# A change to a kernel

A Trainium2 kernel in Tile. Each change is traced through the code before it is run; then its result is given, and at the end why.

## The inputs

From the reference program:

~~~python
D_MODEL = 1024
BATCH = 1
SEQ = 256
DEPTH = 2
GRID_W = 64
CTX_LEN = 256
N_MIXERS = 3
RMS_EPS = 1e-6
ADA_CHUNKS = 6
D_RNN = D_MODEL
RG_BLOCK_W = 256
RG_BLOCKS = D_RNN // RG_BLOCK_W
CONV_WIDTH = 4
CONV_PAD = (2, 1)
LRU_C = 8.0
NA_HEAD_DIM = 64
NA_HEADS = D_MODEL // NA_HEAD_DIM
NA_ROWS_MAX = 8
NA_COLS = 16
FT_GROUPS = 4
FT_GROUP_W = D_MODEL // FT_GROUPS
D_FF = 7 * D_MODEL // 2
N_EXPERTS = 8
TOP_K = 2
kernel_name = "hybrid_rglru_natten_fnet_moe_dit"
_drawn_inputs = setup_inputs
def setup_inputs(seed: int = 0) -> dict:
    key = jax.random.key(seed)
    ks = jax.random.split(key, 32)
    (n_a, n_b, n_c), n_dense, n_moe = _layer_counts(DEPTH)
    d = D_MODEL
    def nrm(k, shape, s):
        return jax.random.normal(k, shape, jnp.float32) * s
    u = jax.random.uniform(ks[11], (n_a, 2, D_RNN), jnp.float32, 0.9, 0.999)
    a0 = u ** (1.0 / LRU_C)
    rg_lambda = jnp.log(a0) - jnp.log1p(-a0)
    return {
        "x": nrm(ks[0], (BATCH, SEQ, d), 1.0),
        "c": nrm(ks[1], (BATCH, d), 1.0),
        "ctx": nrm(ks[2], (BATCH, CTX_LEN, d), 1.0),
        "c_ctx": nrm(ks[3], (d,), 1.0),
        "ada_w": nrm(ks[4], (DEPTH, d, ADA_CHUNKS * d), 0.5 * d ** -0.5),
        "ada_b": nrm(ks[5], (DEPTH, ADA_CHUNKS * d), 0.02),
        "norm_g": 1.0 + nrm(ks[6], (DEPTH, 2, d), 0.1),
        "rg_w_in": nrm(ks[7], (n_a, d, 2 * D_RNN), d ** -0.5),
        "rg_conv_w": nrm(ks[8], (n_a, CONV_WIDTH, D_RNN), CONV_WIDTH ** -0.5),
        "rg_conv_b": nrm(ks[9], (n_a, D_RNN), 0.02),
        "rg_wa": nrm(ks[10], (n_a, 2, RG_BLOCKS, RG_BLOCK_W, RG_BLOCK_W), RG_BLOCK_W ** -0.5),
        "rg_ba": nrm(ks[12], (n_a, 2, D_RNN), 0.02),
        "rg_wi": nrm(ks[13], (n_a, 2, RG_BLOCKS, RG_BLOCK_W, RG_BLOCK_W), RG_BLOCK_W ** -0.5),
        "rg_bi": nrm(ks[14], (n_a, 2, D_RNN), 0.02),
        "rg_lambda": rg_lambda,
        "rg_w_out": nrm(ks[15], (n_a, D_RNN, d), D_RNN ** -0.5),
        "na_w_qkv": nrm(ks[16], (n_b, d, 3 * d), d ** -0.5),
        "na_q_g": 1.0 + nrm(ks[17], (n_b, NA_HEAD_DIM), 0.1),
        "na_k_g": 1.0 + nrm(ks[18], (n_b, NA_HEAD_DIM), 0.1),
        "na_rpb": nrm(ks[19], (n_b, NA_HEADS, 2 * NA_ROWS_MAX - 1, 2 * NA_COLS - 1), 0.1),
        "na_w_o": nrm(ks[20], (n_b, d, d), d ** -0.5),
        "ft_w_out": nrm(ks[21], (n_c, d, d), d ** -0.5),
        "ffn_w_gu": nrm(ks[22], (n_dense, d, 2 * D_FF), d ** -0.5),
        "ffn_w_down": nrm(ks[23], (n_dense, D_FF, d), D_FF ** -0.5),
        "moe_router": nrm(ks[24], (n_moe, d, N_EXPERTS), d ** -0.5),
        "moe_w_gu": nrm(ks[25], (n_moe, N_EXPERTS, d, 2 * D_FF), d ** -0.5),
        "moe_w_down": nrm(ks[26], (n_moe, N_EXPERTS, D_FF, d), D_FF ** -0.5),
    }
def setup_inputs(seed=0):
    import zlib
    import numpy as np
    out = dict(_drawn_inputs(seed))
    spreads = {}
    factors = {'rg_ba': 8.0, 'rg_bi': 8.0, 'na_q_g': 8.0, 'na_k_g': 8.0, 'na_rpb': 28.758}
    for name, (base, spread) in spreads.items():
        noise = np.random.default_rng([zlib.crc32(name.encode()), seed]).standard_normal(out[name].shape)
        drawn = base * np.exp(spread * noise) if base else spread * noise
        out[name] = jnp.asarray(drawn.astype(out[name].dtype))
    for name, factor in factors.items():
        out[name] = (out[name] * factor).astype(out[name].dtype)
    return out
~~~

## The kernel

This version passes the check below. Parts that the changes do not touch are left out, as marked.

~~~python
from contextlib import ExitStack
from functools import partial
import numpy as np
import concourse.bass as bass
import concourse.tile as tile
from concourse import bacc as _bacc
from concourse import mybir
from concourse.bass import ds
from concourse.bass_utils import run_bass_kernel_spmd
F32 = mybir.dt.float32
F32R = mybir.dt.float32r
I32 = mybir.dt.int32
AF = mybir.ActivationFunctionType
OP = mybir.AluOpType
AX = mybir.AxisListType
PSUM = bass.MemoryType.PSUM
P = 128
D = 1024
KT = D // P
T = 256
NT = 2 * T
FF = 3584
FT = FF // P
NE = 8
HEADS = 16
EPS = 1e-6
BIG = 4096.0
C_ADAB, C_G, C_CW, C_CB, C_BA, C_BI, C_LAM, C_QG, C_KG, C_EPS = 0, 96, 128, 160, 168, 184, 200, 216, 217, 218
C_SEL2, C_SEL8 = 219, 223
C_LT = 231
C_SLOT = C_LT + 64
NCOL = C_SLOT + 4
MIXER = (
    "gz.0. conv.5. gz.1. ada.0. in.6. in.7. ada.1. conv.1. gelu.0. conv.2. gelu.1. conv.0. ada.2. "
    "conv.4. decay.0. conv.6. gate.0. gate.2. conv.7. gate.1. sig.0. gate.3. coef.0. sig.2. ada.3. ada.4. "
    "w.0.pd coef.2. one.2. conv.3. sig.1. ada.5. sig.3. ada.6. one.0. coef.1. gz.2. sqrt.2. ada.7. x.0. sqrt.0. "
    "scan.0.d coef.3. gz.3. x.2. gate.4. one.3. gate.6. gate.5. gelu.2. w.5.ap one.1. sqrt.3. sqrt.1. gelu.3. "
    "gate.7. ada.8. gz.4. scan.3.d gz.5. sig.5. sig.4. scan.2.d sig.6. sig.7. coef.5. gate.8. "
    "scan.1.d coef.6. gate.9. gated.0.add coef.7. gate.10. gate.11. gated.1.ppd x.1. coef.4. one.5. gelu.5. one.7. gelu.4. "
    "ada.9. one.4. sqrt.5. one.6. sqrt.6. scan.5.d sqrt.7. scan.7.p scan.6.d sqrt.4. sig.9. sig.10. sig.8. "
    "scan.4.d sig.11. coef.11. coef.10. ada.10. gated.2.ppd gated.3.apd ada.11. coef.9. one.10. one.11. coef.8. one.9. "
    "sqrt.10. sqrt.11. gate.12. one.8. gate.14. sqrt.9. sqrt.8. gate.13. gate.15. scan.11.d sig.15. sig.12. w.8.pd sig.14. "
    "scan.9.p sig.13. scan.8.p scan.10.p coef.12. gated.5.pdd gated.4.ppd w.9.ad gz.6. coef.14. mod.1. gz.7. coef.13. "
    "one.14. one.12. coef.15. po.0. one.13. gelu.6. x.5. one.15. sqrt.12. sqrt.13. po.1. sqrt.14. scan.12.d po.2. scan.14.d "
    "mod.0. po.3. sqrt.15. po.4. w.10.ad scan.13.p po.5. gelu.7. scan.15.p x.7. gated.6.adp gated.7.adp x.4. x.6. po.6. "
    "w.1.pd po.7. x.3.")
# ... lines 47 to 53 stand in the diff
def ADAS(i):
    return (i > 0) + (i == 27)
class Cut:
    def __init__(self, parts):
        self.parts = parts
    def __getitem__(self, at):
        o = at[1].start or 0
        return self.parts[o // 512][:, o % 512:at[1].stop - o // 512 * 512]
class Weights:
    def __init__(self, nc, raw, hi, plan, q, split):
        self.nc, self.raw, self.hi, self.plan, self.q, self.split = nc, list(raw), hi, plan, q, split
        self.i = self.dma = self.spl = 0
        self.t, self.whole = {}, []
        self.spare = [self.raw.pop(0)]
        self.end = self.fine = len(plan)
    def _dma(self):
        while self.raw and self.dma < self.end:
            key, src, width, split = self.plan[self.dma]
            pool = self.raw.pop(0)
            r = pool.tile([P, 2048], F32, name="raw", tag="w")
            if self.dma:
                self.q.dma_start(r[:, :width], src)
            else:
                self.first_halves = [(r[:, h:h + width // 2], src[:, h:h + width // 2]) for h in (0, width // 2)]
            self.t[self.dma] = [r, None, None, pool]
            self.dma += 1
# ... lines 80 to 83 left out
    def _split(self, n):
        self._dma()
        while self.spl < min(n, self.dma):
            key, src, width, split = self.plan[self.spl]
            if split:
                t = self.t[self.spl]
                if split == "cut":
                    t[1], t[2] = (Cut([self.part("w", F32R) for _ in range(4)]) for _ in range(2))
                    for j in range(0, 2048, 512):
                        s = slice(j, j + 512)
                        self.nc.scalar.activation(t[1][:, s], t[0][:, s], AF.Copy)
                        self.nc.vector.tensor_tensor(t[2][:, s], t[0][:, s], t[1][:, s].bitcast(F32), op=OP.subtract)
                    self.raw.append(t[3])
# ... lines 97 to 103 left out
    def in_two(self, how=None, lazy=False):
# ... lines 105 to 108 left out
        hi = self.hi.tile([P, 2048], F32R, name="whi", tag="w")
        pool = self.spare.pop(0)
        lo = pool.tile([P, 2048], F32R, name="wlo", tag="w")
        pieces = 2 if self.spl >= self.fine else 1
        cuts = [slice(i * width // pieces, (i + 1) * width // pieces) for i in range(pieces)]
        def high(part=None):
            for s in cuts if part is None else cuts[part:part + 1]:
                if how and how[0] == "p":
                    self.nc.gpsimd.tensor_scalar(hi[:, s], t[0][:, s], 1.0, 0.0, op0=OP.mult, op1=OP.add)
                else:
                    self.nc.scalar.activation(hi[:, s], t[0][:, s], AF.Copy)
        eng = self.nc.gpsimd if split == "pool" or how and how[1] == "p" else self.nc.vector
        def rest(part=None):
            for s in cuts if part is None else cuts[part:part + 1]:
                eng.tensor_tensor(lo[:, s], t[0][:, s], hi[:, s].bitcast(F32), op=OP.subtract)
            if part == 0:
                return
            self.spare.append(t[3])
            t[1:] = hi, lo, pool
# ... lines 128 to 143 left out
    def get(self, key, hold=False):
# ... lines 145 to 156 left out
        r, hi, lo, pool = self.t.pop(i)
        w = self.plan[i][2]
        if self.plan[i][3] == "cut":
            return hi, lo
        if self.plan[i][3]:
            self.raw.append(pool)
            return hi[:, :w], lo[:, :w]
# ... lines 164 to 167 left out
class Tiles:
# ... lines 169 to 171 left out
        self.t, self.held = {}, []
# ... lines 173 to 179 left out
    def get(self, key):
        assert self.plan[self.i][0] == key and self.i < self.dma, (self.i, self.dma)
        r, pool = self.t.pop(self.i)
        self.held.append(pool)
# ... lines 184 to 187 left out
        self.held = []
        self.load()
def build(tc, a, out):
    nc = tc.nc
    MIXER_STEPS = []
    for step in MIXER.split():
        what, n, how = step.split(".")
        MIXER_STEPS.append((what, int(n), how))
    with tc.tile_pool(name="k", bufs=1) as kp, \
            tc.tile_pool(name="hi", bufs=2) as hip, \
            tc.tile_pool(name="sm", bufs=4) as sp, tc.tile_pool(name="xp", bufs=4) as xp, tc.tile_pool(name="xq", bufs=1) as xq, tc.tile_pool(name="ps", bufs=8, space=PSUM) as pp, ExitStack() as steady, ExitStack() as stack:
        wp = [steady.enter_context(tc.tile_pool(name=f"w{i}", bufs=1)) for i in range(NW)]
        up = stack.enter_context(tc.tile_pool(name="u", bufs=NU))
        def X(name, dt=F32):
# ... lines 202 to 204 left out
        def X8(name, k, pool=xq, dt=F32):
            if k < 4:
                return X(name, dt)
# ... lines 208 to 210 left out
            t[1] -= 1
            if not t[1]:
                del eights[name]
            return t[0][:, (k - 4) * 512:(k - 3) * 512]
        def U(name, dt=F32):
            nonlocal up
            t = up.tile([P, 512], dt, name=name, tag="u")
            return t
        def PS(name):
            t = pp.tile([P, 512], F32, name=name, tag="p")
            return t
        def small(name, shape, dt=F32):
            t = sp.tile(shape, dt, name=name)
            return t
        act, tt, stt, ts = nc.scalar.activation, nc.vector.tensor_tensor, nc.vector.scalar_tensor_tensor, nc.vector.tensor_scalar
        mm = nc.tensor.matmul
        def mm3(ps, wl, wr, first, last):
            (lh, ll), (rh, rl) = wl, wr
            mm(ps, lhsT=lh, rhs=rh, start=first, stop=False)
            mm(ps, lhsT=lh, rhs=rl, start=False, stop=False)
            mm(ps, lhsT=ll, rhs=rh, start=False, stop=last)
        def pool_copy(out, x):
            return nc.gpsimd.tensor_scalar(out, x, 1.0, 0.0, op0=OP.mult, op1=OP.add)
        def split_lo(lo, x, hi):
            tt(lo, x, hi.bitcast(F32), op=OP.subtract)
        cols = kp.tile([P, NCOL], F32, name="cols")
# ... lines 237 to 243 stand in the diff
        zp = [kp.tile([P, 2, T + 4], F32, name=f"zp{i}", tag=f"s{i}") for i in range(2)]
        def col(i, n=1):
            return cols[:, i:i + n]
        plan = []
        def add(key, src, width=2048, split=True):
            plan.append((key, src, width, split))
        for q in range(4):
            add("xz", a["w_xz"][q], 1536)
        for what, n, how in MIXER_STEPS:
            if what == "in" and n == 6:
                add("xz", a["w_xzb"])
            elif what == "ada":
                add("ada0c", a["ada0c"][n], split=False)
            elif what == "gate" and n % 4 == 0:
                add(what, a["w_gate"][n // 4], split=False)
            elif what == "gz" and n % 2 == 0:
                add(what, a["w_gz"][n // 2])
        for i in range(4):
            add("wout", a["w_out"][i])
        order = []
        for q in range(4):
            for i in range(7):
                order.append(("up", 7 * q + i))
                if i == 0 and q:
                    order.append(("down", q - 1))
        order.append(("down", 3))
        left = list(range(28))
        for what, i in order:
            if what == "up":
# ... lines 273 to 276 left out
                for _ in range(ADAS(i)):
# ... lines 278 to 295 left out
        W.part, W.after = U, M
# ... lines 297 to 299 left out
        for k in range(KT):
            t = X8("x", k)
            nc.sync.dma_start(t, a["xT"][:, k])
            x.append(t)
# ... lines 304 to 309 left out
        for k in range(KT):
            adas.append([U("ada") for _ in range(4)])
# ... lines 312 to 322 left out
        nc.vector.memset(cz, 0.0)
        def warm(n):
            ps = PS("warm")
            for _ in range(n):
                mm(ps[:, :P], lhsT=zp[0][:, 0, :P], rhs=zp[0][:, 1, :P], start=True, stop=True)
        warm(32)
        adab = col(C_ADAB, 96).rearrange("p (l c f) -> p l c f", l=2, c=6)
        def ada_dve(raw, l, c, f, vs):
            for v in vs:
                acc = small("acc", [P, 1])
                scr = U("scr")
                nc.vector.tensor_tensor_reduce(scr, raw[:, :512], scb[:, v, :512], 1.0, adab[:, l, c, f:f + 1],
                                               op0=OP.mult, op1=OP.add, accum_out=acc)
                scr = U("scr")
                nc.vector.tensor_tensor_reduce(scr, raw[:, 512:], scb[:, v, 512:], 1.0, acc,
                                               op0=OP.mult, op1=OP.add, accum_out=mod[:, l, c, f, v:v + 1])
        def set_A(n, f0, f1, vs=slice(0, 2)):
# ... lines 340 to 342 left out
            stt(A[:, n, f0:f1, vs], mod[:, l, 3 * i + 1, f0:f1, vs], 1.0, g, op0=OP.add, op1=OP.mult)
        class Norm:
# ... lines 345 to 348 left out
            def _cut(self, xk, vs):
                if len(vs) == 2:
                    return [(slice(0, NT), xk)]
                v = vs[0]
                return [(HALF[v], xk if xk.shape[-1] == T else xk[:, HALF[v]])]
            def add(self, k, xk, vs=None):
                vs = vs or self.vs
                sq = self.sum if k == 0 and self.sum is not None else U("sq")
                for h, xv in self._cut(xk, vs):
                    act(sq[:, h], xv, AF.Square)
                t = slice(vs[0] * T, (vs[-1] + 1) * T)
# ... lines 360 to 363 left out
            def finish(self, s=None, vs=None):
                self.factors(s, vs)
                if s is None:
                    self.turned(vs)
            def factors(self, s=None, vs=None):
                vs = vs or self.vs
                self.s = s = s if s is not None else self.s if self.s is not None else small("std", [P, 4])
                ps = PS("ss")
                b = slice(2 * vs[0], 2 * vs[-1] + 2)
                for i in range(b.start, b.stop):
                    mm(ps[:, i:i + 1], lhsT=self.sum[:, i * P:(i + 1) * P], rhs=ones[:, 0:1], start=True, stop=True)
                act(s[:, b], ps[:, b], AF.Sqrt, scale=1.0 / D, bias=col(C_EPS))
                nc.vector.reciprocal(s[:, b], s[:, b])
            def turned(self, vs=None):
                vs = vs or self.vs
                self.r = self.r if self.r is not None else PS("rstd")
                for i in range(2 * vs[0], 2 * vs[-1] + 2):
                    nc.tensor.transpose(self.r[:, i * P:(i + 1) * P], self.s[:, i:i + 1].to_broadcast([P, P]), ident)
            def start(self, k, xk, vs=None):
                if k not in self.h:
                    self.h[k] = U("hhi", F32R), U("hlo", F32R)
                hi, xr = self.h[k][0], U("xr")
                vs = vs or self.vs
                for v in vs:
                    h = HALF[v]
                    xv = xk[v] if isinstance(xk, tuple) else xk[:, h]
                    stt(xr[:, h], xv, A[:, self.n, k, v:v + 1], self.r[:, h], op0=OP.mult, op1=OP.mult)
                    act(hi[:, h], xr[:, h], AF.Identity, bias=mod[:, self.l, 3 * self.i, k, v:v + 1])
                return k, xr, vs
            def end(self, started):
                k, xr, vs = started
                hi, lo = self.h[k]
                for v in vs:
                    h = HALF[v]
                    stt(lo[:, h], xr[:, h], mod[:, self.l, 3 * self.i, k, v:v + 1], hi[:, h].bitcast(F32), op0=OP.add, op1=OP.subtract)
        HALF = [slice(0, T), slice(T, NT)]
        def boundary(w2, hk, nk, done, nrm, xs, key):
            wn = []
            def old(v, m, ks):
                if ks[0] == 0:
                    po[v, m] = PS("po")
# ... lines 405 to 415 left out
            act(small("std", [P, 4])[:, 0:1], col(C_EPS), AF.Sqrt)
            done(6, po.pop((0, 0)), 0)
            done(7, po.pop((0, 1)), 0)
# ... lines 419 to 424 left out
            pn = [[PS("pn") for _ in range(2)] for _ in range(2)]
            wn = [W.get(key), W.get(key)]
            started = [nrm.start(k, xs[k], (0,)) for k in range(2)]
            for v in range(2):
                for k in range(KT):
# ... lines 430 to 432 left out
                    if k + 2 < KT:
                        started.append(nrm.start(k + 2, xs[k + 2], (v,)))
                    if v == 0:
                        if k == 1:
                            done(6, po.pop((1, 0)), 1)
                        if k == 2:
                            done(7, po.pop((1, 1)), 1)
# ... lines 440 to 443 left out
                        if k >= KT - 2:
                            started.append(nrm.start(k - KT + 2, xs[k - KT + 2], (1,)))
# ... lines 446 to 448 left out
        LAT = slice(T, NT)
        nrm = Norm(0)
        for k in range(KT):
            nrm.add(k, x[k])
            if k == 2:
                act(cz[:, :, 0:2], cT, AF.Silu)
        nrm.factors()
        def ada_first(k):
            ps = PS("ada")
            for i in range(KT):
                j = i % 4
                mm(ps[32 * j:32 * j + 32, :256], lhsT=cz[:, i], rhs=adas[k][i // 2][:, i % 2 * 256:i % 2 * 256 + 256], start=i < 4, stop=i > 3,
                   tile_position=(0, 32 * j), skip_group_check=True)
            adas[k] = None
            s = U("adas")
            act(s[:, :256], ps[:, :256], AF.Copy)
            return s
        def ada_summed(k, s):
            pm = PS("pm")
            for c in range(2):
                mm(pm[:, 2 * c:2 * c + 2], lhsT=s[:, P * c:P * c + P], rhs=col(C_SEL2, 2), start=True, stop=True)
            tt(mod[:, 0, 0:2, k], pm[:, :4].rearrange("p (c v) -> p c v", c=2), adab[:, 0, 0:2, k].unsqueeze(2).to_broadcast([P, 2, 2]), op=OP.add)
# ... lines 471 to 476 left out
        warm(3)
        s = ada_first(0)
        high(1)
        nrm.turned()
        warm(1)
        ada_summed(0, s)
        warm(2)
        pz = [PS("pz") for _ in range(6)]
        for k in range(KT):
            st = nrm.start(k, x[k])
            nrm.end(st)
            if k == 0:
                rest(1)
            if k % 2 == 0:
                wz = W.get("xz")
            o = k % 2 * 768
            for f in range(6):
                if f == 0 and k < 7:
                    s = ada_first(k + 1)
                if f == 1 and k < 7:
                    ada_summed(k + 1, s)
                if f == 3 and k in (1, 3, 5):
                    W._split(W.i + 1)
                mm3(pz[f], [w[:, o + f * P:o + f * P + P] for w in wz], h0[k], k == 0, k == 7)
        W.fine = len(plan)
        qg8 = kp.tile([P, 1], F32, name="qg8")
# ... lines 503 to 509 stand in the diff
        W.split = 0
        def two_parts(name, src, how):
            hi = U(name + "hi", F32R)
            lo = U(name + "lo", F32R)
            if how[0] == "p":
                pool_copy(hi, src)
            else:
                act(hi, src, AF.Copy)
            (nc.gpsimd if how[1] == "p" else nc.vector).tensor_tensor(lo, src, hi.bitcast(F32), op=OP.subtract)
            return hi, lo
        def do_w(n, how):
            W.split_next(how)
        def do_in(f, how):
            if f == 6:
                wz[f] = wz[f + 1] = W.get("xz")
            t = PS("pz")
            for k in range(KT):
                o = k * 256 + f % 2 * P
                mm3(t, [w[:, o:o + P] for w in wz[f]], h0[k], k == 0, k == KT - 1)
            pz.append(t)
            del wz[f]
        def do_decay(n, how):
            lam = col(C_LAM, 16)
            y0, y1, y2 = (small(f"sp{i}", [P, 16]) for i in range(3))
            act(y0, lam, AF.Abs)
# ... lines 535 to 540 left out
            for n in (15, 13, 11, 9, 7, 5, 3):
                stt(y2, y2, 1.0 / n, y1, op0=OP.add, op1=OP.mult)
            stt(y2, y2, 1.0, y0, op0=OP.add, op1=OP.mult)
            ts(y1, lam, -1.0, 0.0, op0=OP.mult, op1=OP.max)
            stt(y2, y2, 2.0, y1, op0=OP.mult, op1=OP.add)
            ts(c4, y2, 4.0, None, op0=OP.mult)
            ts(cm8, y2, -8.0, None, op0=OP.mult)
        def do_conv(f, how):
# ... lines 549 to 554 left out
            for j in range(1, 4):
                stt(tv, b[:, :, j:j + T], col(C_CW + j * KT + f), tv, op0=OP.mult, op1=OP.add)
            z[f] = t
        def do_gz(f, how):
            if f % 2 == 0:
                wz[f] = wz[f + 1] = W.get("gz")
            ps = PS("pgz")
# ... lines 562 to 566 left out
        def do_gelu(f, how):
            t = U("gl")
            act(t, gl[f], AF.Gelu_apprx_tanh)
            gl[f] = t
        def do_gate(i, how):
# ... lines 572 to 575 left out
            for g in range(2):
                ps = PS("pg")
                for k in range(2):
                    mm(ps, lhsT=wg[n][0][:, d, g, k, m * P:(m + 1) * P], rhs=z[2 * n + k], start=k == 0, stop=k == 1)
                ri[i, g] = ps
            if i % 4 == 3:
                W.raw.append(wg.pop(n)[1])
                W._dma()
        def do_sig(i, how):
            n, d, m = i // 4, i // 2 % 2, i % 2
            for g in range(2):
                t = U("ri")
                act(t, ri[i, g], AF.Sigmoid, bias=col((C_BI if g else C_BA) + d * KT + 2 * n + m))
                ri[i, g] = t
        def do_coef(i, how):
# ... lines 591 to 593 left out
            t = U("th")
            c = d * KT + 2 * n + m
            act(t, e, AF.Tanh, scale=c4[:, c:c + 1])
            act(e, e, AF.Exp, scale=cm8[:, c:c + 1])
            ri[i, 2] = t
        def do_one(i, how):
            e, t = ri[i, 0], ri[i, 2]
            stt(t, e, 1.0, t, op0=OP.add, op1=OP.mult)
            stt(e, t, 2.0, t, op0=OP.subtract, op1=OP.mult)
# ... lines 603 to 606 left out
        def do_scan(i, how):
# ... lines 608 to 614 left out
            else:
                a0, a1 = slice(T - 1, None, -1), slice(NT - 1, T - 1, -1)
# ... lines 617 to 632 left out
        def do_ada(i, how):
            g, k, n = i // 8, i % 8, 4 if i > 7 else 8
            if k == 0:
                ada_ps[g] = PS("ada")
            ps = ada_ps[g]
            raw = W.get("ada0c")
            for j in range(4):
                mm(ps[32 * j:32 * j + 32, :], lhsT=cz[:, 2 * k + j // 2 if g else k], rhs=raw[:, 512 * j:512 * j + 512],
                   start=k == 0, stop=k == n - 1, tile_position=(0, 32 * j), skip_group_check=True)
            if k == n - 1:
                ada_ps[g] = U("adas")
                act(ada_ps[g], ps, AF.Copy)
        def do_mod(g, how):
            s = ada_ps.pop(g)
            pm = PS("pm")
            nc_ = 1 if g else 2
            for i in range(4):
                l = s[:, P * i:P * i + P]
                if g:
                    for j in range(2):
                        mm(pm[:, 4 * i:4 * i + 4], lhsT=l, rhs=col(C_SEL8 + 4 * j, 4), start=j == 0, stop=j == 1)
                else:
                    mm(pm[:, 8 * i:8 * i + 8], lhsT=l, rhs=col(C_SEL8, 8), start=True, stop=True)
            pv = pm[:, :16 * nc_].rearrange("p (i c h v) -> p c h i v", i=4, c=nc_, h=2)
            for c in range(nc_):
                for h in range(2):
                    tt(mod[:, 0, 2 + 2 * g + c, 4 * h:4 * h + 4], pv[:, c, h],
                       adab[:, 0, 2 + 2 * g + c, 4 * h:4 * h + 4].unsqueeze(2).to_broadcast([P, 4, 2]), op=OP.add)
        def do_po(k, how):
            for j in range(NPO):
                if k == 0:
                    wz["po", j] = W.get("wout")
                for m in range(2):
                    if k == 0:
                        po[2 * j + m] = PS("po")
                    o = k * 256 + m * P
                    mm3(po[2 * j + m], [w[:, o:o + P] for w in wz["po", j]], ys[k], k == 0, k == KT - 1)
        steps = dict(w=do_w, decay=do_decay, conv=do_conv, gz=do_gz, gelu=do_gelu, gate=do_gate, sig=do_sig, coef=do_coef,
                     one=do_one, sqrt=do_sqrt, scan=do_scan, gated=do_gated, x=do_x, ada=do_ada, mod=do_mod, po=do_po)
        steps["in"] = do_in
        needs = {"sqrt": ["one"], "scan": ["sqrt"], "coef": ["sig", "decay"], "one": ["coef"], "gelu": ["gz"], "sig": ["gate"]}
        done = set()
        for what, n, how in MIXER_STEPS:
            for w in needs.get(what, []):
                assert (w, 0 if w == "decay" else n) in done
            if what in ("po", "ada") and n % 8:
                assert (what, n - 1) in done
            if what == "mod":
                assert ("ada", 4 * n + 7) in done
            if what == "gated":
                assert ("gelu", n) in done
                for d in range(2):
                    assert ("scan", 4 * (n // 2) + 2 * d + n % 2) in done
            done.add((what, n))
            steps[what](n, how)
        scb = kp.tile([P, 2, D], F32, name="scb", tag="scb")
# ... lines 689 to 693 left out
        def residual(xk, ps, l, c, k, vs=(0, 1)):
            for v in vs:
                h = slice(v * T, (v + 1) * T)
                stt(xk[:, h], ps[:, h], mod[:, l, c, k, v:v + 1], xk[:, h], op0=OP.mult, op1=OP.add)
# ... lines 698 to 701 left out
        for d in range(6):
            if d // 2 < NPO:
                ps = po.pop(d)
            else:
# ... lines 706 to 708 left out
                ps = PS("po")
# ... lines 710 to 726 left out
        xl = None
        def down_done(d, ps, v):
            h = HALF[v]
            stt(xl[:, d] if v else x[d][:, h], ps[:, h], mod[:, 0, 5, d, v:v + 1], x[d][:, h], op0=OP.mult, op1=OP.add)
            nrm.add(d, xl[:, d] if v else x[d][:, h], (v,))
        for what, i in order:
            if what == "up":
                if i < 2:
                    pg, pu = pp2[i]
                else:
                    w2 = W.get("up")
                    pg, pu = PS("pg"), PS("pu")
# ... lines 739 to 741 left out
                sg = U("sg")
                act(sg, pg, AF.Silu)
                tt(sg, sg, pu, op=OP.mult)
                hi = U("fhi", F32R)
                lo = U("flo", F32R)
                act(hi, sg, AF.Copy)
                split_lo(lo, sg, hi)
                hf[i] = hi, lo
                for _ in range(ADAS(i)):
# ... lines 751 to 756 left out
                    if l and c == 4 and f == 6:
                        set_A(3, 0, KT, slice(1, 2))
            else:
                if i == 3:
                    nrm = Norm(2)
                    xl = kp.tile([P, KT, T], F32, name="xl", tag="scb")
                for j in range(4):
# ... lines 764 to 767 left out
                    for m in range(2):
                        d = 2 * j + m
                        ps = PS("pd")
# ... lines 771 to 785 left out
        pk = boundary(W.get("down"), [hf[21 + k] for k in range(7)], 7, down_done, nrm,
                      [(x[k][:, :T], xl[:, k]) for k in range(KT)], "wk")
# ... lines 788 to 793 left out
        for name in ("selS", "selB"):
            for i in range(2):
                raw = U(name)
                nc.gpsimd.dma_start(raw, a[name][:, i])
                sels.append(U(name, F32R))
# ... lines 799 to 801 left out
        def parts(x, n):
            hi, lo = U("sqhi", F32R), U("sqlo", F32R)
            act(hi[:, :n], x[:, :n], AF.Copy)
            nc.gpsimd.tensor_tensor(lo[:, :n], x[:, :n], hi[:, :n].bitcast(F32), op=OP.subtract)
            return hi, lo
        def head_sums(f, x, ps, n):
            sq = U("sq")
            act(sq[:, :n], x, AF.Square)
            two = parts(sq, n)
            def rest():
                for i in range(2):
                    mm(ps[:, :n], lhsT=sel(0, f), rhs=two[i][:, :n], start=f + i == 0, stop=f + i == KT)
            late.append(rest)
        def factors(ps, n):
            r = U("std")
            act(r[:, :n], ps[:, :n], AF.Sqrt, scale=1.0 / 64, bias=col(C_EPS))
            nc.vector.reciprocal(r[:, :n], r[:, :n])
            return parts(r, n)
        def normalize(f, x, g, two, n):
            ps = PS("pb")
            for i in range(2):
                mm(ps[:, :n], lhsT=sel(1, f), rhs=two[i][:, :n], start=i == 0, stop=i == 1)
            stt(x, x, g, ps[:, :n], op0=OP.mult, op1=OP.mult)
        kraw, qraw = [], []
        pss = PS("ssk")
        for f in range(KT):
            if f > 3:
                if f % 2 == 0:
                    w2 = W.get("wk")
                pk.append(PS("pk"))
# ... lines 832 to 834 left out
                if f > 4:
                    for _ in range(2 if f < 7 else 1):
# ... lines 837 to 840 left out
            kraw.append(t)
        del pk
        psq = PS("ssq")
        for f in range(KT):
            if f % 2 == 0:
                w2 = W.get("wq")
                t = U("qraw")
            ps = PS("pq")
# ... lines 849 to 851 left out
            for _ in range(2 if f == 0 else 1):
# ... lines 853 to 860 left out
            qraw.append(x)
# ... lines 862 to 873 left out
        biases, scores, probs, pts, vs, os_ = {}, {}, {}, {}, [[None] * 2 for _ in range(4)], {}
        def operands(h):
            biases[h] = U("bias")
            nc.sync.dma_start(biases[h], a["bias"][h])
        def score(h):
# ... lines 879 to 881 left out
            for i in (h, h + 1):
                scores[i] = [(PS("ps"), U("pt"), small("st", [P, 8])) for _ in range(2)]
            for qt in range(2):
                for e in range(2):
                    r = slice(64 * e, 64 * e + 64)
                    mm(scores[h + e][qt][0], lhsT=qraw[p][r, qt * P:(qt + 1) * P], rhs=kraw[p][r], start=True, stop=True,
                       tile_position=(64 * e, 0))
            kraw[p] = qraw[p] = None
            if h == 14:
                W.raw.append(xq)
                W._dma()
        def maxima(h):
            bias = biases.pop(h)
            for qt, (ps, pt, st) in enumerate(scores[h]):
                nc.vector.tensor_reduce(st[:, 0:1], ps[:, :T], axis=AX.X, op=OP.max)
# ... lines 897 to 902 left out
        def normed(h):
            probs[h] = []
            for ps, pt, st in scores.pop(h):
                nc.vector.reciprocal(st[:, 4:5], st[:, 3:4])
                probs[h].append((pt, st))
# ... lines 908 to 910 left out
        def turned(h):
            pr = probs.pop(h)
            ps = [PS("ptt") for _ in range(2)]
# ... lines 914 to 918 left out
        def turned_copy(h):
            for j in range(2):
                t = U("ptc")
# ... lines 922 to 924 left out
        def values(h):
# ... lines 926 to 929 left out
            po = PS("po")
            for t in range(4):
                for e in range(2):
                    c = p % 4 * P + 64 * e
                    mm(po[64 * e:64 * e + 64, :T], lhsT=vs[t][p // 4][:, c:c + 64], rhs=pt[e][t // 2][:, t % 2 * T:(t % 2 + 1) * T],
                       start=t == 0, stop=t == 3, tile_position=(0, 64 * e), skip_group_check=True)
# ... lines 936 to 944 left out
        def step(i):
            for f, d in STEPS:
                if 0 <= i + d < HEADS and (early is False or d > 2):
# ... lines 948 to 951 left out
        for c in range(2):
            pv = [PS("pv") for _ in range(4)]
            for kh in range(2):
# ... lines 955 to 964 left out
                if c == 0 and kh == 0:
                    cb = kp.tile([P, NE], F32, name="cb")
                    pb = PS("pb")
                    for k in range(KT):
                        mm(pb[:, :NE], lhsT=mod[:, 1, 3, k, 1:2].to_broadcast([P, P]), rhs=rt[:, k], start=k == 0, stop=k == KT - 1)
                    nc.vector.tensor_copy(cb, pb[:, :NE])
                if c == 0 and kh == 1:
                    for i in range(-6, -4 + LEAD):
                        step(i)
            for t in range(4):
                vs[t][c] = U("v")
# ... lines 976 to 981 left out
        with tc.manual_schedule():
            for i in range(-4 + LEAD, HEADS + 3):
# ... lines 984 to 986 left out
        up = stack.enter_context(tc.tile_pool(name="m", bufs=NM, reuse_waits="tile"))
        M.free += [stack.enter_context(tc.tile_pool(name=f"m{i}", bufs=1, reuse_waits="tile")) for i in range(NR)]
# ... lines 989 to 992 left out
        exact = U("exact", F32R)
# ... lines 994 to 996 left out
        ht = [[kp.tile([P, 512], F32, name="ht", tag=f"s{2 * q + h}") for h in range(2)] for q in range(2)]
        nrm = Norm(3, (1,))
        pl = [PS("pl") for _ in range(2)]
        def project(d, w2):
            ps = PS("po")
# ... lines 1002 to 1005 left out
            stt(xl[:, d], ps[:, :T], mod[:, 1, 2, d, 1:2], xl[:, d], op0=OP.mult, op1=OP.add)
            t = U("xa")
            ts(t[:, :T], xl[:, d], A[:, 3, d, 1:2], None, op0=OP.mult)
            rest()
            nrm.add(d, xl[:, d])
            return t
        def logits(d, t):
            for q in range(2):
                mm(pl[q][:, :NE], lhsT=t[:, q * P:(q + 1) * P], rhs=rt[:, d], start=d == 0, stop=d == KT - 1)
        def turn_tokens(d, t):
            ps = PS("pht")
            for q in range(2):
                nc.tensor.transpose(ps[:, q * P:(q + 1) * P], t[:, q * P:(q + 1) * P], ident)
            for q in range(2):
                act(ht[q][d // 4][:, (d % 4) * P:(d % 4 + 1) * P], ps[:, q * P:(q + 1) * P], AF.Copy)
        rs = kp.tile([P, 4], F32, name="rs")
        xa = {}
        for d in range(KT):
            if d % 2 == 0:
                w2 = W.get("wo")
            xa[d] = project(d, w2)
            if d:
                logits(d - 1, xa[d - 1])
            if 0 < d <= KT - 3:
                turn_tokens(d - 1, xa.pop(d - 1))
            if d == KT - 3:
                act(rs[:, 0:1], col(C_EPS), AF.Sqrt)
        M.free += W.raw + W.spare + [hip] * 2 + [lent]
        M.load()
        nrm.finish(rs)
        logits(KT - 1, xa[KT - 1])
# ... lines 1037 to 1050 stand in the diff
        lo_ = lg.unsqueeze(2).to_broadcast([P, 2, NE, NE])
        tt(wk2, lo_, le, op=OP.is_equal)
        tt(wk, lo_, le, op=OP.is_gt)
        tt(wk2, wk2, a_lt(cols, NE).unsqueeze(1).to_broadcast([P, 2, NE, NE]), op=OP.mult)
        tt(wk, wk, wk2, op=OP.add)
        nc.vector.tensor_reduce(rank, wk, axis=AX.X, op=OP.add)
        rank = rank.rearrange("p q e -> p (q e)")
        ts(sel, rank, 2.0, None, op0=OP.is_lt)
        ps = PS("pp")
        mm(ps[:, :NE], lhsT=trir, rhs=sel[:, :NE], start=True, stop=True)
        mm(ps[:, NE:2 * NE], lhsT=trir, rhs=sel[:, NE:], start=True, stop=False)
        mm(ps[:, NE:2 * NE], lhsT=onesr, rhs=sel[:, :NE], start=False, stop=True)
        posf = pos.rearrange("p q e -> p (q e)")
        ts(posf, rank, 2.0, BIG, op0=OP.is_ge, op1=OP.mult)
        nc.vector.tensor_reduce(mx, lg, axis=AX.X, op=OP.max)
        tt(gates, lg, mx.unsqueeze(2).to_broadcast([P, 2, NE]), op=OP.subtract)
        act(gates, gates, AF.Exp)
        act(rs[:, 0:1], col(C_EPS), AF.Silu)
        tt(posf, posf, ps[:, :2 * NE], op=OP.add)
        pc = PS("pc")
        mm(pc[:, :NE], lhsT=onesr, rhs=sel[:, :NE], start=True, stop=False)
        mm(pc[:, :NE], lhsT=onesr, rhs=sel[:, NE:], start=False, stop=True)
        ng = kp.tile([P, NE], F32, name="ng")
        ngi = kp.tile([P, NE], I32, name="ngi")
        ts(ng, pc[:, :NE], float(G), None, op0=OP.is_gt)
        for g in range(2, NG):
            stt(ng, pc[:, :NE], float(g * G), ng, op0=OP.is_gt, op1=OP.add)
        nc.vector.tensor_copy(ngi, ng)
        mosti = kp.tile([P, 1], I32, name="mosti")
        def gates_and_most():
            most = small("most", [P, 1])
            nc.vector.tensor_reduce(most, pc[:, :NE], axis=AX.X, op=OP.max)
            nc.vector.tensor_copy(mosti, most)
            tt(gates, gates, sel.bitcast(F32).rearrange("p (q e) -> p q e", q=2), op=OP.mult)
            nc.vector.tensor_reduce(mx, gates, axis=AX.X, op=OP.add)
            nc.vector.reciprocal(mx, mx)
            tt(gates, gates, mx.unsqueeze(2).to_broadcast([P, 2, NE]), op=OP.mult)
        def onehots(pos_e):
            oh = U("oh")
# ... lines 1090 to 1092 left out
        def gather(oh, h):
            ps = PS("pgx")
            for k in range(4):
                for q in range(2):
                    mm(ps[:, k * P:(k + 1) * P], lhsT=ht[q][h][:, k * P:(k + 1) * P],
                       rhs=oh[:, q * P:(q + 1) * P], start=q == 0, stop=q == 1)
            xg = X("xg")
            for k in range(4):
                o, b = slice(k * P, (k + 1) * P), mod[:, 1, 3, 4 * h + k, 1:2]
# ... lines 1102 to 1106 left out
        def way_back(pos_e, gate_e):
            ps = PS("pw")
            for i, v in enumerate((pos_e, gate_e)):
                for q in range(2):
                    nc.tensor.transpose(ps[:, i * T + q * P:i * T + (q + 1) * P], v[:, q:q + 1].to_broadcast([P, P]), ident)
            oht = otp.tile([P, NG * T], F32R, name="oht")
            gs = small("gs", [P, NG])
            scr = U("scr")
            for g in range(NG):
# ... lines 1116 to 1120 left out
        def up_jobs(ps, xg, w, c, i, g):
            n = 512 if c < 3 else T
            for k in (i,) if c < 3 else (2 * i, 2 * i + 1):
                for q in range(4):
                    o = 0 if c < 3 else (k % 2) * D
                    mm(ps[g][G * q:G * (q + 1), :n], lhsT=xg[k // 4][:, (k % 4) * P + g * G:(k % 4) * P + (g + 1) * G],
                       rhs=w[:, o + q * n:o + (q + 1) * n], start=k == 0, stop=k == KT - 1, tile_position=(0, G * q),
                       skip_group_check=True)
        def down_jobs(ps, w, i, g):
            for j in range(2):
                for h in range(2):
                    q = 2 * h + j
                    mm(ps[g][G * q:G * (q + 1)], lhsT=mt[:, (g * FT + 2 * i + j) * G:(g * FT + 2 * i + j + 1) * G],
                       rhs=w[:, j * D + h * 512:j * D + (h + 1) * 512], start=i == 0, stop=i == FT // 2 - 1,
                       tile_position=(0, G * q), skip_group_check=True)
        def groups(n, job):
            def more(g):
                if n is None:
# ... lines 1139 to 1142 left out
            def rest(g):
                job(g)
                if g + 1 < NG:
                    more(g + 1)
            more(1)
        def banks(name):
            ps = [PS(name) for _ in range(NG)]
            for g in range(1, NG):
                nc.vector.memset(ps[g], 0.0)
            return ps
        def hidden(ps, c):
            s = []
            n = T if c < 3 else P
            for g in range(NG):
                if g % 2 == 0:
                    s2 = U("ms")
                o = s2[:, g % 2 * T:g % 2 * T + n]
                act(o, ps[g][:, :n], AF.Silu)
                tt(o, o, ps[g][:, n:2 * n], op=OP.mult)
                s.append(o)
            return s
        def turn(s, c):
            n = 2 if c < 3 else 1
            for g2 in range(2):
                ps = PS("pt")
                for g in (2 * g2, 2 * g2 + 1):
                    for b in range(n):
                        nc.tensor.transpose(ps[:, g % 2 * T + b * P:g % 2 * T + (b + 1) * P], s[g][:, b * P:(b + 1) * P], ident)
                o = mt.rearrange("p (g t) -> p g t", g=NG)[:, 2 * g2:2 * g2 + 2, c * T:c * T + n * P]
                i = ps.rearrange("p (g t) -> p g t", g=2)[:, :, :n * P]
                if g2:
# ... lines 1174 to 1196 stand in the diff
            def pieces(c, sizes, key, job):
                i = 0
                for size in sizes:
                    ws = []
                    for _ in range(size):
                        ws.append((i, tiles.get(key)))
                        job(*ws[-1], 0)
                        if i == 2 and s:
                            turn(s, c - 1)
                        between(c, i)
                        i += 1
                    groups(n, lambda g: [job(*w, g) for w in ws])
                    tiles.release()
            for c, sizes in enumerate(UP_PIECES):
                ps = banks("pu")
                pieces(c, sizes, "mup", lambda i, w, g: up_jobs(ps, xg, w, c, i, g))
                s = hidden(ps, c)
            py = banks("py")
            pieces(4, DOWN_PIECES, "mdown", lambda i, w, g: down_jobs(py, w, i, g))
            return py
        xg = [gather(onehots(pos[:, :, 0]), 0), None]
        xg[1] = gather(onehots(pos[:, :, 0]), 1)
        gates_and_most()
        done = None
        for e in range(NE):
            n = nc.tensor.value_load(ngi[0:1, e:e + 1], min_val=0, max_val=NG - 1)
            back, xg2, oh = [], [], []
            def between(c, i):
                nonlocal done
                if (c, i) == (0, 4) and done:
                    combine(*done)
                    done = None
                if (c, i) == (1, 4):
                    back.extend(way_back(pos[:, :, e], gates[:, :, e]))
                if e + 1 < NE and (c, i) == (4, 4):
                    oh.append(onehots(pos[:, :, e + 1]))
                if e + 1 < NE and c == 4 and i in (8, 10):
# ... lines 1234 to 1242 stand in the diff
        with tc.If(n_most > P):
            with tc.For_i(0, NE, 1) as e:
                pe, ge = small("sp0", [P, 2]), small("sp1", [P, 2])
                nc.vector.tensor_copy(pe, pos[:, :, ds(e, 1)].rearrange("p q o -> p (q o)"))
                nc.vector.tensor_copy(ge, gates[:, :, ds(e, 1)].rearrange("p q o -> p (q o)"))
                ts(pe, pe, -float(P), None, op0=OP.add)
                sub = []
                add_expert(lambda *v: sub.append(v), a["m_up"], a["m_down"], ds(e, 1))
                V = Tiles(nc, M.free, sub, nc.sync)
                V.load()
                oh = onehots(pe)
                xg = [gather(oh, h) for h in range(2)]
                back = way_back(pe, ge)
                combine(expert(V, xg, None, lambda c, i: None), back)
            for k in range(KT):
                nc.sync.dma_start(out[:, k], xl[:, k])
def a_lt(cols, n):
    return cols[:, C_LT:C_LT + n * n].rearrange("p (e o) -> p e o", e=n)
def add_expert(add, up, down, e):
    for i in range(28):
        add("mup", up[e, i].rearrange("o p n -> (o p) n"))
    for i in range(14):
        add("mdown", down[e, i].rearrange("o p n -> (o p) n"))
SHAPES = {
    "xT": (P, KT, NT), "cT": (P, KT, 2), "c2": (2, D), "cols": (P, NCOL), "cst": (P, 4, P), "router": (P, KT, NE),
    "selS": (P, 2, 512), "selB": (P, 2, 512), "bias": (HEADS, P, 2 * T),
# ... lines 1269 to 1293 left out
def _layout(x, c, ctx, c_ctx, ada_w, ada_b, norm_g, rg_w_in, rg_conv_w, rg_conv_b, rg_wa, rg_ba, rg_wi, rg_bi, rg_lambda,
# ... lines 1295 to 1307 left out
    o["cols"] = np.concatenate([
        _cols(ada_b), _cols(norm_g.reshape(4, D)), _cols(rg_conv_w[0]), _cols(rg_conv_b), _cols(rg_ba[0]), _cols(rg_bi[0]),
        _cols(rg_lambda[0]), np.tile(na_q_g[0], 2)[:, None], np.tile(na_k_g[0], 2)[:, None], np.full((P, 1), EPS, f),
        sel2, sel8, lt, (np.arange(P) % G).astype(f)[:, None] + G * np.arange(NG, dtype=f)[None]], 1)
# ... lines 1312 to 1320 left out
    w0 = ada_w[0].reshape(D, 6, D)
# ... lines 1322 to 1365 left out
~~~

## The check

Each version is built for the chip and then run in the instruction-level simulator with its race detector on. The run must end, and the outputs must be finite and agree with the reference within bounds. A version can fail by a data race, a semaphore race, a deadlock, NaN or inf, wrong values, a read of memory that it has not written, or a refusal by the build. The simulator fills memory that was never written with NaN and refuses most reads of bytes that still belong to an earlier tile. Tile gives a tile its slot at its first write; tiles of one tag take their slots in the order in which the code first writes them, while other ready work may be reordered; a deadlock over slots is found when the kernel is built. The race detector takes semaphore waits and drains, with what follows from them, as order. Queue order serves between TensorE's matmuls and transposes, except in the row-tile case below; on another engine it does not order a compute instruction's write after an earlier compute instruction's read, whatever the distance. It also counts as data races, when nothing orders them, two engines on one PSUM bank and 32-partition quadrant, reads included; two matmuls from different row tiles of one tiling mode into one bank and quadrant; and two Pool instructions in which different Q7 cores both read or both write the same 16 partitions, the cores being counted from each operand's start partition. A wait on an engine's compute instruction covers its earlier compute instructions. Most reads of SBUF or PSUM bytes last written under another tensor's name are refused, padding included.

## Change 1, to the kernel above

~~~diff
--- before.py
+++ after.py
@@ -47,7 +47,7 @@
 NPO = 1
 STEPS = [('operands', 4), ('score', 3), ('maxima', 3), ('exps', 2), ('turned', 1), ('values', 0), ('values_split', -1),
          ('normed', 2), ('turned_copy', 1), ('scaled', 2)]
-NW, NU, NM, NR, LEAD = 7, 45, 8, 7, 3
+NW, NU, NM, NR, LEAD = 7, 45, 7, 8, 3
 UP_PIECES, DOWN_PIECES = ((4, 4), (8,), (8,), (4,)), (5, 5, 4)
 G = 32
 NG = P // G
@@ -237,7 +237,7 @@
         cst = kp.tile([P, 4, P], F32, name="cst")
         ones, ident, tri, iota = (cst[:, i] for i in range(4))
         cT = kp.tile([P, KT, 2], F32, name="cT")
-        cz = kp.tile([P, KT, 32], F32, name="cz")
+        cz = kp.tile([P, KT, 32], F32, name="cz", tag="cz")
         mod = kp.tile([P, 2, 6, KT, 2], F32, name="mod")
         A = kp.tile([P, 4, KT, 2], F32, name="A")
         rt = kp.tile([P, KT, NE], F32, name="rt")
@@ -503,7 +503,7 @@
         ts(qg8, col(C_QG), 0.125, None, op0=OP.mult)
         W.split = 2
         del x
-        c4 = kp.tile([P, 16], F32, name="c4")
+        c4 = kp.tile([P, 16], F32, name="c4", tag="c4")
         cm8 = kp.tile([P, 16], F32, name="cm8")
         z, gl, ys, wg, wz, ri, ada_ps, po = {}, {}, {}, {}, {}, {}, {}, {}
         x = {}
@@ -1037,14 +1037,14 @@
         for d in sorted(xa):
             turn_tokens(d, xa.pop(d))
         del os_
-        lg = kp.tile([P, 2, NE], F32, name="lg")
+        lg = kp.tile([P, 2, NE], F32, name="lg", tag="c4")
         for q in range(2):
             stt(lg[:, q], pl[q][:, :NE], rs[:, 2 + q:3 + q], cb, op0=OP.mult, op1=OP.add)
         gates = kp.tile([P, 2, NE], F32, name="gates")
         pos = kp.tile([P, 2, NE], F32, name="pos")
         sel = kp.tile([P, 2 * NE], F32R, name="sel")
         mx = small("mx", [P, 2])
-        rank = small("rank", [P, 2, NE])
+        rank = kp.tile([P, KT, 32], F32, name="rank", tag="cz")[:, 0, :2 * NE].rearrange("p (q e) -> p q e", q=2)
         wk = U("wk")[:, :2 * NE * NE].rearrange("p (q e o) -> p q e o", q=2, e=NE)
         wk2 = U("wk2")[:, :2 * NE * NE].rearrange("p (q e o) -> p q e o", q=2, e=NE)
         le = lg.unsqueeze(3).to_broadcast([P, 2, NE, NE])
@@ -1174,23 +1174,28 @@
                     act(o, i, AF.Copy)
                 else:
                     nc.vector.tensor_copy(o, i)
-        def combine(py, back):
-            ps = [PS("pc") for _ in range(4)]
+        def combine(py, back, done=lambda k: None):
+            parts = []
             for g in range(NG):
-                hi, lo = U("yhi", F32R), U("ylo", F32R)
+                hi, lo = ((U if g else X)(v, F32R) for v in ("yhi", "ylo"))
                 act(hi, py[g], AF.Copy, scale=back[1][:, g:g + 1])
                 stt(lo, py[g], back[1][:, g:g + 1], hi.bitcast(F32), op0=OP.mult, op1=OP.subtract)
-                for m in range(4):
-                    for v in (hi, lo):
-                        for h in range(2):
-                            r = slice(64 * h, 64 * (h + 1))
-                            mm(ps[2 * h + m // 2][:, m % 2 * T:(m % 2 + 1) * T], lhsT=v[r, m * P:(m + 1) * P],
-                               rhs=back[0][r, g * T:(g + 1) * T], start=g == 0 and m % 2 == 0 and v is hi,
-                               stop=g == NG - 1 and v is lo, tile_position=(64 * h, 0), skip_group_check=True)
-            for b in range(4):
-                for m in range(2):
-                    k = 2 * b + m
-                    stt(xl[:, k], ps[b][:, m * T:(m + 1) * T], mod[:, 1, 5, k, 1:2], xl[:, k], op0=OP.mult, op1=OP.add)
+                parts.append((hi, lo))
+            for b in range(2):
+                ps = [PS("pc") for _ in range(2)]
+                for g in range(NG):
+                    for m in range(2):
+                        for i, v in enumerate(parts[g]):
+                            for h in range(2):
+                                r = slice(64 * h, 64 * (h + 1))
+                                mm(ps[h][:, m * T:(m + 1) * T], lhsT=v[r, (2 * b + m) * P:(2 * b + m + 1) * P],
+                                   rhs=back[0][r, g * T:(g + 1) * T], start=g + m + i == 0, stop=g == NG - 1 and i == 1,
+                                   tile_position=(64 * h, 0), skip_group_check=True)
+                for h in range(2):
+                    for m in range(2):
+                        k = 4 * h + 2 * b + m
+                        stt(xl[:, k], ps[h][:, m * T:(m + 1) * T], mod[:, 1, 5, k, 1:2], xl[:, k], op0=OP.mult, op1=OP.add)
+                        done(k)
         mt = mtp.tile([P, NG * FT * G], F32, name="mt")
         def expert(tiles, xg, n, between):
             s = None
@@ -1234,9 +1239,7 @@
                     xg2.append(gather(oh[0], i // 2 - 4))
             done = expert(M, xg, n, between), back
             xg = xg2
-        combine(*done)
-        for k in range(KT):
-            nc.sync.dma_start(out[:, k], xl[:, k])
+        combine(*done, lambda k: nc.sync.dma_start(out[:, k], xl[:, k]))
         assert W.i == len(plan) and M.i == len(plan2)
         done = None
         n_most = nc.values_load(mosti[0:1, 0:1], min_val=0, max_val=T)
~~~

### Trace

1. Hunks in order.
 - `NM, NR` go from 8, 7 to 7, 8: pool "m" has 7 slots of 2048 B, and there are eight 8192 B weight pools.
 - `cz` and `c4` get explicit tags in `kp`.
 - `lg` moves into tag "c4", and `rank` leaves `sm` for tag "cz", as a [P,8,32] tile viewed as [P,2,8].
 - `combine` first makes all four hi/lo pairs (pair 0 from X, pairs 1 to 3 from U). It then does two passes of two PSUM banks, and calls `done(k)` per output row.
 - The final `combine` is handed a lambda that issues the `out` DMA; the trailing DMA loop goes.

2. Does `rank` overwrite a live `cz`? `cz` is read as `lhsT=cz[...]` in `ada_first` and `do_ada`, both in the mixer. The second-layer modulation code printed uses `scb`. The tag has one slot, so the first write of `rank` waits for the release of `cz`, which follows those matmuls. None of them waits for anything from the router, so no cycle arises.

3. Is the view of `rank` legal and written? `[:, 0, :2 * NE]` is [P,16] with unit step, and the rearrange gives [P,2,8]. `tensor_reduce(rank, wk, axis=AX.X...)` reduces [P,2,8,8] to exactly those 16 elements. The later `"p q e -> p (q e)"` reads the same 16 under the name `rank`. The other 240 elements are never read.

4. Does `lg` clash with `c4`? `c4` is [P,16], `lg` [P,2,8]: 64 B each. `c4` is last read by `act(t, e, AF.Tanh, scale=c4[:, c:c + 1])` in `do_coef`. The two `stt(lg[:, q], ...)` fill all 16 elements before `le`, `lo_`, `mx` and `gates` read them. `cm8` is untouched.

5. Space in the expert phase, as far as printed. hi 16384, xp 8192, xq 8192, seven w pools 57344: 90112. m: 7×2048 + 8×8192 = 79872. `mt` 14336, and `oht` 4096 if single. Sum 188416. The SBUF page of the Trainium skill gives about 208 KiB usable, about 212,800 B, leaving about 24,400.
 `kp` with 32 B rounding: cols 1216, cst 2048, cT 64, cz 1024, mod 768, A 256, rt 256, s0 to s3 8256, scb/xl 8192, c4/cm8/gates/pos/sel 320, small ones about 192, so about 22592. `sm` visible tags, four slots each: about 1536. Total about 24128, some 300 B under. The bufs of `otp` and any unprinted `kp` tile stand in omitted lines, so the sum cannot be finished. The new sharing saves 320 B (`lg` 64, `rank` 4×64), and the printed figures fit.

6. Do 7 U slots hold the new `combine`? Pairs 1, 2 and 3 need 6 tiles alive together until pass b=1. `exact` would be a seventh, but its last visible use through `onesr`/`trir` is the `pc` matmuls before the experts. Even if held it makes 7. At hook (0,4) of expert e+1, the `ms` tiles of e were turned at (4,2) and `oh` was consumed by the gathers at (4,8) and (4,10). So 6 slots come free with no help from later code. `hidden` of c=0 asks for two `ms` after combine and at worst waits for combine's matmuls, which precede its consumers.

7. U before the experts: at d=7 of the wo loop xa[5], xa[6], xa[7], `exact`, the norm sum and one `sq` are live: 6 of 7. `wk`, `wk2` come after `turn_tokens` has read the xa tiles. Lines 1002 to 1005 are left out, so any U there cannot be counted.

8. Does X hold pair 0? X has 4 slots in `xp`. At e=0: xg(0) takes 2, xg(1) takes 2 at (4,8) and (4,10). At e=1 (0,4), hi and lo need two: xg(0) was last read in the up jobs of e=0, c=3, so its slots are free. At (4,8) of e=1, xg(2) needs two: hi/lo were released after b=1. A middle trip e=4 repeats this; the last `combine` has no next xg. The second argument of `X(name, dt=F32)` accepts F32R, and `X8` calls it the same way; the row is 512 wide as the `xT` slices are.

9. PSUM at (0,4): `pu` holds 4 banks (three touched by memset, one by the jobs) and `py` 4. Do the `pc` tiles wait for a `py` that cannot be freed? Every `py[g]` is read by `act(hi...)` and `stt(lo...)` before the first `pc` matmul, and steps 6 and 8 give all 8 destinations slots. So all four py banks free without PE help; pass 0 takes two, pass 1 two more. This closes the slot cycle that a smaller NM raised.

10. Index check. Old: bank 2h + m//2, half m%2, row k = 4h + m for m in 0..3. New: v columns (2b+m), bank ps[h], half m, `k = 4 * h + 2 * b + m`. With b=1, m=0, h=1: columns 256 to 383 of partitions 64 to 127, k=6; old m=2, h=1 gives k=6. All eight k occur, in order 0,1,4,5,2,3,6,7.

11. Accumulation. Start is `g + m + i == 0`: once per bank, on the first matmul issued there. By the PSUM page of the Trainium skill this clears the whole bank over the written quadrants (M=128, all four), so m=1's first matmul overwrites and the rest add. Per half, 4 groups × 2 parts accumulate, as before.

12. Row tiles. h=0 at (0,0) writes only ps[0], h=1 at (64,0) only ps[1]. The PSUM page warns of different row tiles in one bank. Within a pass banks differ; between tiles a bank passes through the release that follows the DVE `stt` readers, or the ACT/DVE readers of `py`.

13. Operands. `stt(lo, py[g], scalar, hi.bitcast(F32))` has one PSUM tensor input, legal for VectorE; the hi and lo tiles are written over all 512 columns and 128 partitions before matmuls read them.

14. Output. `done` is a parameter, shadowing the outer name inside `combine` only; `combine(*done, lambda ...)` passes py, back, callback. Each DMA follows the `stt` that writes the same `xl[:, k]`, so Tile orders it. The fallback's writes of `xl` and `out` lie later in the traced code, with dependencies on these accesses. The default callback does nothing.

15. Overlay of m on the old u region: pool m shrinks by one slot, the weight pools start 2048 B lower, and `reuse_waits="tile"` makes a writer wait for earlier tiles. The slots of `os_` are in unprinted code; a weight load waiting on them holds up no printed producer of `os_`. Nothing printed turns this into a cycle.

16. Weighing: no certain fault. The riskiest new access is the set of eight simultaneous hi/lo tiles against full PSUM, closed by `((U if g else X)(v, F32R) ...)` with six U and two X slots free at (0,4). Residual risk lies in the space total and the pool overlay. The forecast is a pass.

Verdict before the run: it passes the check (chance of passing: 82 in 100).

### Result

The version passed the check.

## Why change 1 passed

A near version deadlocked:

~~~text
DeadlockException: Deadlock detected!
Tile ylo_8726 (needed by I-8728, InstTensorScalarPtr from kernel.py::1182) is waiting for a slot of tag 'u' of pool 'm' (bufs=7); all of that tag's slots are held by yhi_8665, yhi_8685, yhi_8705, yhi_8725, ylo_8666, ylo_8686, ylo_8706.
Tile pc_8664 (needed by I-8678, InstMatmult from kernel.py::1187) is waiting for a slot of tag 'p' of pool 'ps' (bufs=8); all of that tag's slots are held by pc_8661, pc_8662, pc_8663, pu_8575, pu_8576, pu_8577, pu_8578, py_8262.
Tile raw_8816 (needed by I-8817, InstDMACopy from kernel.py::177) is waiting for a slot of tag 'w' of pool 'w0' (bufs=1); all of that tag's slots are held by raw_8360.
[cut]
~~~

From that version to this one (the hunks that bear on the fault; one other is left out):

~~~diff
--- before.py
+++ after.py
@@ -1175,21 +1175,26 @@
                 else:
                     nc.vector.tensor_copy(o, i)
-        def combine(py, back):
-            ps = [PS("pc") for _ in range(4)]
+        def combine(py, back, done=lambda k: None):
+            parts = []
             for g in range(NG):
-                hi, lo = U("yhi", F32R), U("ylo", F32R)
+                hi, lo = ((U if g else X)(v, F32R) for v in ("yhi", "ylo"))
                 act(hi, py[g], AF.Copy, scale=back[1][:, g:g + 1])
                 stt(lo, py[g], back[1][:, g:g + 1], hi.bitcast(F32), op0=OP.mult, op1=OP.subtract)
-                for m in range(4):
-                    for v in (hi, lo):
-                        for h in range(2):
-                            r = slice(64 * h, 64 * (h + 1))
-                            mm(ps[2 * h + m // 2][:, m % 2 * T:(m % 2 + 1) * T], lhsT=v[r, m * P:(m + 1) * P],
-                               rhs=back[0][r, g * T:(g + 1) * T], start=g == 0 and m % 2 == 0 and v is hi,
-                               stop=g == NG - 1 and v is lo, tile_position=(64 * h, 0), skip_group_check=True)
-            for b in range(4):
-                for m in range(2):
-                    k = 2 * b + m
-                    stt(xl[:, k], ps[b][:, m * T:(m + 1) * T], mod[:, 1, 5, k, 1:2], xl[:, k], op0=OP.mult, op1=OP.add)
+                parts.append((hi, lo))
+            for b in range(2):
+                ps = [PS("pc") for _ in range(2)]
+                for g in range(NG):
+                    for m in range(2):
+                        for i, v in enumerate(parts[g]):
+                            for h in range(2):
+                                r = slice(64 * h, 64 * (h + 1))
+                                mm(ps[h][:, m * T:(m + 1) * T], lhsT=v[r, (2 * b + m) * P:(2 * b + m + 1) * P],
+                                   rhs=back[0][r, g * T:(g + 1) * T], start=g + m + i == 0, stop=g == NG - 1 and i == 1,
+                                   tile_position=(64 * h, 0), skip_group_check=True)
+                for h in range(2):
+                    for m in range(2):
+                        k = 4 * h + 2 * b + m
+                        stt(xl[:, k], ps[h][:, m * T:(m + 1) * T], mod[:, 1, 5, k, 1:2], xl[:, k], op0=OP.mult, op1=OP.add)
+                        done(k)
         mt = mtp.tile([P, NG * FT * G], F32, name="mt")
         def expert(tiles, xg, n, between):
~~~

The tight place is hook `(0, 4)`, where a finished expert is combined during the next expert's first up pass. `pu` holds four PSUM banks and `py` the other four, so each `pc` bank must come from a `py` bank that has been read out.

The near version kept the old `combine` with seven `u` slots. Its message shows a closed ring. `ylo_8726`, the eighth operand, finds all seven slots held by four `yhi` and three `ylo`. Without it the `stt` that reads the last `py` bank cannot run, so `py_8262` stays. `pc_8664`, the fourth `pc`, needs that bank. The old loop uses all four `pc` banks already in group 0, so likely no pair was fully consumed and no `u` slot came back. The `raw_8816` wait is likely downstream. The original kernel was protected by `NM` = 8: all eight operands fitted.

The new line `((U if g else X)(v, F32R) for v in ("yhi", "ylo"))` puts two operands in X and six in U, under the seven slots. All four `py` banks are then read out with no matmul needed. `ps = [PS("pc") for _ in range(2)]` also halves the banks wanted at once. The deciding rule, that a tile gets its slot at first write and waits for a release, is the builder's, shown by the message.

The trace in hindsight. The forecast was right. Step 9 decided it, resting on the slot counts of steps 6 and 8: all eight operands find slots without TensorE, so every `py` bank can free without any `pc` matmul. The message confirms its bank picture of four `pu` and four `py` at the start.

Recounted: 188416 B, 24128 B, six U tiles, k order 0,1,4,5,2,3,6,7.

Steps 5 and 7 rested partly on left-out lines and said so; step 6's end of `exact` relies on unprinted definitions of `trir` and `onesr`, and step 15's lower weight pools are a guess at layout. The pass settles that space suffices and that the m overlay makes no slot cycle; it settles nothing about the chip.

To carry over. When a pool loses a slot, count the tiles that must be alive before the first consumer can finish, together with the PSUM banks that consumer needs: here one missing operand slot kept a `py` bank from the fourth `pc`.
